# A change to a kernel

A Trainium2 kernel in Tile. Each change is traced through the code before it is run; then its result is given, and at the end why.

## The inputs

From the reference program:

~~~python
D_MODEL = 2048
BATCH = 1
SEQ = 256
DEPTH = 2
MLA_HEADS = 8
MLA_NOPE = 128
MLA_ROPE = 64
MLA_QK = MLA_NOPE + MLA_ROPE
MLA_V = 128
MLA_Q_RANK = 512
MLA_KV_RANK = 512
MLA_WIDTH = MLA_HEADS * MLA_V
ROPE_THETA = 10000.0
Q_BLOCK = 128
SGU_GROUPS = 8
SGU_CHUNK = 128
SGU_WIDTH = 1024
SGU_GROUP_DIM = SGU_WIDTH // SGU_GROUPS
GLA_HEADS = 4
GLA_DK = 128
GLA_DV = 256
GLA_GATE_RANK = 16
GLA_TAU = 16.0
GLA_CHUNK = 128
GLA_WIDTH = GLA_HEADS * GLA_DV
N_BRANCH = 3
BRANCH_WIDTH = 1024
EPS = 1e-6
IN_SIZES = (MLA_Q_RANK, MLA_KV_RANK, MLA_ROPE, MLA_WIDTH,
            SGU_WIDTH, SGU_WIDTH, SGU_WIDTH,
            GLA_HEADS * GLA_DK, GLA_HEADS * GLA_DK, GLA_WIDTH, GLA_GATE_RANK, GLA_WIDTH,
            N_BRANCH * D_MODEL)
IN_COLS = sum(IN_SIZES)
IN_SPLITS = tuple(int(c) for c in np.cumsum(IN_SIZES)[:-1])
kernel_name = "hybrid_mla_sgu_gla_gated_merge"
_drawn_inputs = setup_inputs
def setup_inputs(seed: int = 0) -> dict:
    key = jax.random.key(seed)
    ks = jax.random.split(key, 20)
    f32 = jnp.float32
    def nrm(k, shape, fan_in, mult=1.0):
        return jax.random.normal(k, shape, f32) * (fan_in ** -0.5) * mult
    def gain(k, shape):
        return 1.0 + 0.02 * jax.random.normal(k, shape, f32)
    x = jax.random.normal(ks[0], (BATCH, SEQ, D_MODEL), f32)
    offset = jax.random.randint(ks[1], (BATCH, 1), 0, SEQ, dtype=jnp.int32)
    positions = (offset + jnp.arange(SEQ, dtype=jnp.int32)[None, :]).astype(jnp.int32)
    return {
        "x": x,
        "positions": positions,
        "norm_g": gain(ks[2], (DEPTH, D_MODEL)),
        "w_in": nrm(ks[3], (DEPTH, D_MODEL, IN_COLS), D_MODEL),
        "mla_cq_norm": gain(ks[4], (DEPTH, MLA_Q_RANK)),
        "mla_ckv_norm": gain(ks[5], (DEPTH, MLA_KV_RANK)),
        "mla_w_uq": nrm(ks[6], (DEPTH, MLA_Q_RANK, MLA_HEADS * MLA_QK), MLA_Q_RANK),
        "mla_w_ukv": nrm(ks[7], (DEPTH, MLA_KV_RANK, MLA_HEADS * (MLA_NOPE + MLA_V)), MLA_KV_RANK),
        "mla_q_norm": gain(ks[8], (DEPTH, MLA_QK)),
        "mla_k_norm": gain(ks[9], (DEPTH, MLA_QK)),
        "sgu_v_norm": gain(ks[10], (DEPTH, SGU_WIDTH)),
        "sgu_w_s": nrm(ks[11], (DEPTH, SGU_GROUPS, SGU_CHUNK, SGU_CHUNK), SGU_CHUNK),
        "sgu_b_s": 1.0 + 0.02 * jax.random.normal(ks[12], (DEPTH, SGU_GROUPS, SGU_CHUNK), f32),
        "gla_w_a2": nrm(ks[13], (DEPTH, GLA_GATE_RANK, GLA_HEADS * GLA_DK), GLA_GATE_RANK),
        "gla_b_a": 0.1 * jax.random.normal(ks[14], (DEPTH, GLA_HEADS * GLA_DK), f32),
        "gla_o_norm": gain(ks[15], (DEPTH, GLA_DV)),
        "w_branch": nrm(ks[16], (DEPTH, N_BRANCH, BRANCH_WIDTH, D_MODEL), BRANCH_WIDTH),
        "w_out": nrm(ks[17], (DEPTH, D_MODEL, D_MODEL), D_MODEL, 0.5),
    }
def setup_inputs(seed=0):
    import zlib
    import numpy as np
    out = dict(_drawn_inputs(seed))
    spreads = {}
    factors = {'norm_g': 4.987,
     'mla_cq_norm': 8.0,
     'mla_ckv_norm': 8.0,
     'mla_q_norm': 8.0,
     'mla_k_norm': 8.0,
     'sgu_v_norm': 8.0,
     'sgu_b_s': 8.0,
     'gla_b_a': 5.994,
     'gla_o_norm': 8.0}
    for name, (base, spread) in spreads.items():
        noise = np.random.default_rng([zlib.crc32(name.encode()), seed]).standard_normal(out[name].shape)
        drawn = base * np.exp(spread * noise) if base else spread * noise
        out[name] = __import__('jax').numpy.asarray(drawn.astype(out[name].dtype))
    for name, factor in factors.items():
        out[name] = (out[name] * factor).astype(out[name].dtype)
    return out
~~~

## The kernel

This version passes the check below. Parts that the changes do not touch are left out, as marked.

~~~python
from contextlib import ExitStack
import numpy as np
import concourse.bass as bass
import concourse.tile as tile
from concourse import mybir
from concourse._compat import with_exitstack
F32 = mybir.dt.float32
F32R = mybir.dt.float32r
I32 = mybir.dt.int32
AF = mybir.ActivationFunctionType
ALU = mybir.AluOpType
AX = mybir.AxisListType
P = 128
D = 2048
S = 256
NT = 2
DEPTH = 2
KT = D // P
NH = 8
EPS = 1e-6
SCALE = 192.0 ** -0.5
NEG = -3.0e38
GELU_C0 = 0.7978845608028654
GELU_C1 = 0.044715
SPLIT_OFF = 6000
_COL = dict(cq=0, ckv=512, kr=1024, za=1088, u=2112, v=3136, zb=4160, qc=5184, kc=5696,
            vc=6208, ar=7232, zc=7248, gate=8272)
class Weights:
    def __init__(self, nc, tc, pools, big, small):
        self.nc, self.tc = nc, tc
        self.raw, self.hi, self.lo = pools
        self.big, self.small = big, small
        self.nb = self.ns = 0
    def chunk(self, kts, ncols):
        nc, n = self.nc, kts * ncols
        if ncols == 512:
            src = self.big[self.nb]
            self.nb += 1
        else:
            src = self.small[self.ns]
            self.ns += 1
        step = 512 if ncols == 512 and self.nb <= 2 else n
        with self.tc.high_priority(offset=SPLIT_OFF):
            raw = self.raw.tile([P, 1024], F32, tag="wraw", name="wraw")
            hi = self.hi.tile([P, 1024], F32R, tag="whi", name="whi")
            lo = self.lo.tile([P, 1024], F32R, tag="wlo", name="wlo")
# ... lines 47 to 53 left out
def trunk(ctx: ExitStack, tc: tile.TileContext, a, out, taps=None):
    nc = tc.nc
    pool = lambda name, bufs, **k: ctx.enter_context(tc.tile_pool(name=name, bufs=bufs, **k))
    const = pool("const", 1)
    wraw, whi, wlo = pool("wraw", 4), pool("whi", 3), pool("wlo", 3)
    k8, k4, k2 = pool("k8", 12), pool("k4", 8), pool("k2", 5)
    sm = pool("sm", 2)
# ... lines 61 to 63 left out
    def t8(name, dt=F32):
        return k8.tile([P, 2048], dt, tag="k8", name=name)
    def t4(name, dt=F32):
        return k4.tile([P, 1024], dt, tag="k4", name=name)
    def t2(name, dt=F32):
        return k2.tile([P, 512], dt, tag="k2", name=name)
    def ts(name, n=16, bufs=None):
        return sm.tile([P, n], F32, tag=f"s_{name}", name=name, bufs=bufs)
    def pA(name="pA"):
        return psA.tile([P, 512], F32, tag="pA", name=name)
    def pB(name="pB"):
        return psB.tile([P, 512], F32, tag="pB", name=name)
    act = nc.scalar.activation
    V = nc.vector
    def load(name, shape, dt=F32):
        t = const.tile(list(shape), dt, name=f"c_{name}")
        nc.scalar.dma_start(t, a[name])
        return t
    neghalf = const.tile([P, 16], F32, name="neghalf")
    nc.gpsimd.memset(neghalf, -0.5)
    first_in = const.tile([P, 64 + S], F32, name="first_in")
    with tc.high_priority(offset=3 * SPLIT_OFF):
        act(const.tile([P, 16], F32, name="warm"), neghalf, AF.Tanh)
        nc.scalar.dma_start(first_in, a["gx"][:, 0:64 + S])
    gains = first_in[:, 0:64].rearrange("p (l i) -> p l i", l=DEPTH)
    def gain(l, i, n=1):
        return gains[:, l, i:i + n]
    def rsqrt(ss, n, inv, name):
        m = ts(f"m_{name}")
        V.tensor_scalar(m[:, :n], ss, inv, EPS, ALU.mult, ALU.add)
        r = ts(f"r_{name}")
        nc.gpsimd.tensor_tensor(r[:, :n], m[:, :n], neghalf[:, :n], ALU.pow)
        return r[:, :n]
    tabs = const.tile([P, DEPTH, 2, 2, NT, 64], F32, name="tabs")
    def rotary_tables():
        posf = const.tile([P, NT], F32, name="posf")
        V.tensor_copy(posf, pos_i)
        ang = const.tile([P, NT, 32], F32, name="ang")
        for t in range(NT):
            V.tensor_scalar(ang[:, t, :], invf, posf[:, t:t + 1], None, ALU.mult)
        turns = const.tile([P, NT, 32], F32, name="turns")
        BIG = 12582912.0
# ... lines 106 to 108 left out
        for bits in (8, 8, 8):
            e = int(np.floor(np.log2(two_pi)))
            c = np.floor(two_pi * 2.0 ** (bits - 1 - e)) / 2.0 ** (bits - 1 - e)
            parts.append(float(c))
            two_pi -= c
        parts.append(float(np.float32(two_pi)))
        for c in parts:
            V.scalar_tensor_tensor(ang, turns, -c, ang, ALU.mult, ALU.add)
        PI_LO = 3.1415925
        V.tensor_scalar(ang, ang, PI_LO, -PI_LO, ALU.min, ALU.max)
        sin = const.tile([P, NT, 32], F32, name="sin")
        cos = const.tile([P, NT, 32], F32, name="cos")
        act(sin, ang, AF.Sin)
        act(cos, ang, AF.Sin, scale=0.5)
        V.tensor_tensor(cos, cos, cos, ALU.mult)
        V.tensor_scalar(cos, cos, -2.0, 1.0, ALU.mult, ALU.add)
        for l in range(DEPTH):
            for j in range(2):
                g = rope_g[:, l, j, :]
                b = lambda s: g[:, s:s + 32].unsqueeze(1).broadcast_to([P, NT, 32])
                V.tensor_tensor(tabs[:, l, j, 0, :, 0:32], cos, b(0), ALU.mult)
                V.tensor_tensor(tabs[:, l, j, 0, :, 32:64], cos, b(32), ALU.mult)
                V.scalar_tensor_tensor(tabs[:, l, j, 1, :, 0:32], sin, -1.0, b(32), ALU.mult, ALU.mult)
                V.tensor_tensor(tabs[:, l, j, 1, :, 32:64], sin, b(0), ALU.mult)
    W = Weights(nc, tc, (wraw, whi, wlo), a["w_big"], a["w_small"])
    work, pending = [], set()
    def step():
        while work:
            try:
                next(work[0])
                return
            except StopIteration:
                work.pop(0)
    def pause(n):
        for _ in range(n):
            yield
    def finish():
        while work:
            step()
    def block(lhs, kts, before=None):
        acc = [pA(f"acc{t}") for t in range(NT)]
        for kt in range(0, kts, 2):
# ... lines 151 to 164 left out
    def narrow_block(lhs, kts, ncols):
        acc = pA("accT")
        for kt in range(0, kts, 8):
            hs, ls = W.chunk(8, ncols)
            for k, (wh, wl) in enumerate(zip(hs, ls)):
                xh, xl, of = lhs[kt + k]
                o = acc[0:ncols, 0:S]
                nc.tensor.matmul(o, wh, xh, start=kt + k == 0, stop=False)
                nc.tensor.matmul(o, wh, xl, start=False, stop=False)
                nc.tensor.matmul(o, wl, xh, start=False, stop=kt + k == kts - 1)
                step()
        return acc
    def split(hi, lo, src, scale):
        act(hi, src, AF.Copy, scale=scale)
        V.scalar_tensor_tensor(lo, src, scale, hi.bitcast(F32), ALU.mult, ALU.subtract)
    def hl(tiles):
        v = [(t.rearrange("p (h k s) -> p h k s", h=2, k=4), id(t)) for t in tiles]
        return [(t[:, 0, k, :], t[:, 1, k, :], of) for t, of in v for k in range(4)]
    def transpose2(src, b):
        p = pB("ptr")
        for k in range(2):
            for t in range(NT):
                nc.tensor.transpose(p[:, k * S + t * P:k * S + (t + 1) * P],
                                    src[:, t, (b + k) * P:(b + k + 1) * P], ident)
        return p
    def transpose_split(src, scale, name):
        dst = t8(name, F32R)
        pending.add(id(dst))
        dv = dst.rearrange("p (h k s) -> p h (k s)", h=2, k=4)
        def steps():
            yield from pause(4)
            for kk in range(0, 4, 2):
                p = transpose2(src, kk)
                if callable(scale):
                    for k in range(2):
                        c = slice((kk + k) * S, (kk + k + 1) * S)
                        split(dv[:, 0, c], dv[:, 1, c], p[:, k * S:(k + 1) * S], scale(kk + k))
                else:
                    c = slice(kk * S, (kk + 2) * S)
                    split(dv[:, 0, c], dv[:, 1, c], p, scale)
                if kk == 2:
                    pending.discard(id(dst))
                yield
        work.append(steps())
        return dst
# ... lines 210 to 212 left out
    def first_input(j, k0, k1):
        dv = xT[j].rearrange("p (h k s) -> p h k s", h=2, k=4)
        if (j, k0) == (0, 0):
            raw = first_in[:, 64:]
        else:
            raw = t4("xTraw")
            nc.scalar.dma_start(raw[:, k0 * S:k1 * S], a["gx"][:, 64 + (4 * j + k0) * S:64 + (4 * j + k1) * S])
        for k in range(k0, k1):
            split(dv[:, 0, k, :], dv[:, 1, k, :], raw[:, k * S:(k + 1) * S], gain(0, 4 * j + k))
    with tc.high_priority(offset=2 * SPLIT_OFF):
        first_input(0, 0, 1)
    def next_input(kt):
        for at, which in ((0, (0, 1, 4)), (2, (1, 0, 4)), (6, (2, 0, 4)), (10, (3, 0, 4))):
            if kt == at:
                with tc.high_priority(offset=SPLIT_OFF):
                    first_input(*which)
    ident = load("ident", (P, P))
    mask = load("mask", (P, 256))
    tri = load("tri", (P, P))
    lvl = load("lvl", (P, 7, 64), I32)
    invf = load("invf", (P, 32))
    pos_i = load("pos", (P, NT), I32)
    rope_g = load("rope_g", (P, DEPTH, 2, 64))
    tri16 = const.tile([P, P], F32, name="tri16")
    V.tensor_scalar(tri16, tri, 1.0 / 16.0, None, ALU.mult)
    x1 = [dram.tile([S, 512], F32, name=f"x1_{nb}") for nb in range(4)]
    for l in range(DEPTH):
        lhs = hl(xT)
        first = block(lhs, KT, next_input if l == 0 else None)
        if l == 0:
            ssx = ts("ssx")
            for t in range(NT):
                x0 = t8("x0")
                nc.sync.dma_start(x0, a["x"][t * P:(t + 1) * P, :])
                for j in range(4):
                    junk = t2("junk")
                    act(junk, x0[:, j * 512:(j + 1) * 512], AF.Square, accum_out=ssx[:, t * 4 + j:t * 4 + j + 1])
        ssr = ts("ssr")
        V.tensor_reduce(ssr[:, :NT], ssx[:, 0:8].rearrange("p (t j) -> p t j", t=NT), AX.X, ALU.add)
        r = rsqrt(ssr[:, :NT], NT, 1.0 / D, "x")
        rs = ts("rs", 16)
# ... lines 254 to 263 left out
        for j in range(2):
            acc = first if j == 0 else block(lhs, KT)
            for t in range(NT):
                junk = t2("junk")
                act(junk, acc[t], AF.Square, scale=col(r, t), accum_out=ssc[:, 2 * j + t:2 * j + t + 1])
                act(cl[j][:, t, :], acc[t], AF.Copy, scale=col(r, t))
        rc = rsqrt(ssc[:, 0:4], 4, 1.0 / 512, "c")
        cT = [transpose_split(cl[j], lambda k, j=j: gain(l, 16 + 4 * j + k), f"cT{j}") for j in range(2)]
        if l == 0:
            rotary_tables()
        acc = narrow_block(lhs, KT, 80)
        kaT = t2("kaT")
        V.tensor_copy(kaT[0:80, 0:S], acc[0:80, 0:S])
        kr = ts("kr", 128, 1)
        ar = ts("ar", 32)
        sskr = ts("sskr")
        arT = sm.tile([32, S], F32, tag="arT", name="arT", bufs=1)
        V.memset(arT, 1.0)
        wa = sm.tile([17, 512], F32, tag="wa", name="wa", bufs=1)
        nc.gpsimd.dma_start(wa, a["w_a"][l])
        la = t4("la").rearrange("p (t c) -> p t c", t=NT)
        def decay():
            yield from pause(2)
            pk = pB("pk")
            for t in range(NT):
                o = pk[:, t * P:t * P + 80]
                nc.tensor.transpose(o, kaT[0:80, t * P:(t + 1) * P], ident[0:80, 0:80])
                junk = t2("junk")
                act(junk[:, 0:64], o[:, 0:64], AF.Square, scale=col(r, t), accum_out=sskr[:, t:t + 1])
                act(kr[:, t * 64:(t + 1) * 64], o[:, 0:64], AF.Copy, scale=col(r, t))
                act(ar[:, t * 16:(t + 1) * 16], o[:, 64:80], AF.Copy, scale=col(r, t))
            yield from pause(3)
            p = pB("par")
            for t in range(NT):
                nc.tensor.transpose(p[0:16, t * P:(t + 1) * P], ar[:, t * 16:(t + 1) * 16], ident)
            V.tensor_copy(arT[0:16, :], p[0:16, 0:S])
            yield from pause(3)
            for t in range(NT):
                p = pB("pz")
                nc.tensor.matmul(p, arT[0:17, t * P:(t + 1) * P], wa, start=True, stop=True)
                e = t2("e")
                act(e, p, AF.Abs)
                act(e, e, AF.Exp, scale=-1.0)
                act(e, e, AF.Ln, bias=1.0)
                V.scalar_tensor_tensor(la[:, t, :], p, 0.0, e, ALU.min, ALU.subtract)
                yield
        work.append(decay())
        def gate_silu(dst):
            for j in range(2):
                acc = block(lhs, KT)
                for t in range(NT):
                    th = t2("th")
                    act(th, acc[t], AF.Tanh, scale=col(scal["half"], t))
                    V.scalar_tensor_tensor(dst[:, t, j * 512:(j + 1) * 512], th, 1.0, acc[t],
                                           ALU.add, ALU.mult)
# ... lines 319 to 349 left out
        rqs = ts("rqs")
        V.tensor_scalar(rqs, rq, SCALE, None, ALU.mult)
        def rotate(dst, tmp, src, j, shape):
            TA, TB = tabs[:, l, j, 0], tabs[:, l, j, 1]
            bc = lambda T, s, n: T[:, :, s:s + n].unsqueeze(2).broadcast_to([P, NT, shape, n])
            V.tensor_tensor(dst, src, bc(TA, 0, 64), ALU.mult)
            V.tensor_tensor(tmp[:, :, :, 0:32], src[:, :, :, 32:64], bc(TB, 0, 32), ALU.mult)
            V.tensor_tensor(tmp[:, :, :, 32:64], src[:, :, :, 0:32], bc(TB, 32, 32), ALU.mult)
            V.tensor_tensor(dst, dst, tmp, ALU.add)
# ... lines 359 to 379 left out
        def attention():
            yield from pause(16)
            for b in range(0, NH, 2):
                act(qTn[:, b * S:(b + 2) * S], transpose2(qn, b), AF.Copy, scale=qkg)
                yield
                V.tensor_copy(kTn[:, b * S:(b + 2) * S], transpose2(kn, b))
                yield
                if b % 4 == 0:
                    act(qTr[:, b // 2 * S:(b // 2 + 2) * S], transpose2(qrr3, b // 2), AF.Copy)
                    yield
                    V.tensor_copy(kTr[:, b // 2 * S:(b // 2 + 2) * S], transpose2(krs3, b // 2))
                    yield
            def scores(i, h0):
                nk = (i + 1) * P
                p = pB("psc")
                mx = ts("mx", 4)
                out = []
                for h in (h0, h0 + 1):
                    o = p[:, (h - h0) * 256:(h - h0) * 256 + nk]
                    nc.tensor.matmul(o, qTn[:, h * S + i * P:h * S + (i + 1) * P], kTn[:, h * S:h * S + nk],
                                     start=True, stop=False)
                    rr, c = slice((h % 2) * 64, (h % 2) * 64 + 64), (h // 2) * S
                    nc.tensor.matmul(o, qTr[rr, c + i * P:c + (i + 1) * P], kTr[rr, c:c + nk],
                                     start=False, stop=True)
                    s = sm.tile([P, 256], F32, tag="s_sm", name="smx", bufs=6)
                    V.tensor_tensor_reduce(s[:, :nk], o, mask[:, 256 - nk:256], 1.0, NEG, ALU.add, ALU.max,
                                           mx[:, h - h0:h - h0 + 1])
                    out.append(s)
                    yield
                nb = ts("nbias", 4)
                V.scalar_tensor_tensor(nb[:, 0:2], mx[:, 0:2], -1.0, rqs[:, i * 8 + h0:i * 8 + h0 + 2],
                                       ALU.mult, ALU.mult)
                for h in (h0, h0 + 1):
                    s = out[h - h0]
                    act(s[:, :nk], s[:, :nk], AF.Exp, bias=nb[:, h - h0:h - h0 + 1],
                        scale=rqs[:, i * 8 + h:i * 8 + h + 1], accum_out=lsum[:, i * 8 + h:i * 8 + h + 1])
                return out
            pairs = [(i, h) for i in range(NT) for h in range(0, NH, 2)]
            yield from pause(4)
            ahead = yield from scores(*pairs[0])
            yield from pause(4)
            for n, (i, h0) in enumerate(pairs):
                sms = ahead
                if n + 1 < len(pairs):
                    ahead = yield from scores(*pairs[n + 1])
                nk, hh = (i + 1) * P, h0 // 4 * 4
                pts = []
                for s in sms:
                    pt = pB("ppt")
                    for j in range(i + 1):
                        nc.tensor.transpose(pt[:, j * P:(j + 1) * P], s[:, j * P:(j + 1) * P], ident)
                    pT = sm.tile([P, 256], F32, tag="s_pT", name="pT", bufs=3)
                    V.tensor_copy(pT[:, :nk], pt[:, :nk])
                    pts.append(pT)
                    yield
                if h0 == hh:
                    po = pB("ppv")
                for h, pT in zip((h0, h0 + 1), pts):
                    for j in range(i + 1):
                        nc.tensor.matmul(po[:, (h - hh) * P:(h - hh + 1) * P], pT[:, j * P:(j + 1) * P],
                                         vv[:, j, h * P:(h + 1) * P], start=j == 0, stop=j == i)
                    yield
                if h0 > hh:
                    rl = ts("rl", 8)
                    V.reciprocal(rl[:, 0:4], lsum[:, i * 8 + hh:i * 8 + hh + 4])
                    V.tensor_scalar(rl[:, 0:4], rl[:, 0:4], col(r, i), None, ALU.mult)
                    for h in range(hh, hh + 4):
                        c = slice(h * P, (h + 1) * P)
                        V.scalar_tensor_tensor(ya[:, i, c], po[:, (h - hh) * P:(h - hh + 1) * P],
                                               rl[:, h - hh:h - hh + 1], sza[:, i, c], ALU.mult, ALU.mult)
        work.append(attention())
        qk = t8("qk").rearrange("p (j t c) -> p j t c", j=2, t=NT)
        for j in range(2):
            acc = block(lhs, KT)
# ... lines 454 to 468 left out
        AT = t4("AT")
        ATv = AT.rearrange("p (h c s) -> p h c s", h=4, c=NT)
        V.tensor_tensor(ATv, ident.unsqueeze(1).unsqueeze(1).broadcast_to([P, 4, NT, P]),
                        dg.rearrange("p (c h) -> p h c", c=NT).unsqueeze(3).broadcast_to([P, 4, NT, P]), ALU.mult)
        bT = t4("bT")
        qkT = t8("qkT").rearrange("p (j n) -> p j n", j=2)
        S0 = t2("S0")
        yc = t8("yc").rearrange("p (t c) -> p t c", t=NT)
        def gla():
            yield from pause(4)
            for hp in range(2):
                p = pB("pb")
                for hq in range(2):
                    for c in range(NT):
                        h = hp * 2 + hq
                        nc.tensor.matmul(p[:, hq * S + c * P:hq * S + (c + 1) * P], la[:, c, h * P:(h + 1) * P],
                                         tri16, start=True, stop=True)
                act(bT[:, hp * 512:(hp + 1) * 512], p, AF.Copy)
                yield
            for j in range(2):
                for hp in range(2):
                    act(qkT[:, j, hp * 512:(hp + 1) * 512], transpose2(qk[:, j], hp * 2), AF.Copy)
                    yield
            def factors(lv):
                half = P >> lv
                X = t4("X")
                n = 1024 // (2 * half)
                v = lambda ap: ap.rearrange("p (n two j) -> p n two j", two=2, j=half)
                b4, x4 = v(bT), v(X)
                ref = b4[:, :, 0, half - 1:half].broadcast_to([P, n, half])
                V.tensor_tensor(x4[:, :, 0, :], ref, b4[:, :, 0, :], ALU.subtract)
                if lv == 0:
                    act(x4[:, :, 0, :], x4[:, :, 0, :], AF.Exp)
                    act(x4[:, :, 1, :], b4[:, :, 1, :], AF.Exp)
                else:
                    V.tensor_tensor(x4[:, :, 1, :], b4[:, :, 1, :], ref, ALU.subtract)
                    act(X, X, AF.Exp)
                V.tensor_tensor(x4[:, :, 0, :], x4[:, :, 0, :], v(qkT[:, 1])[:, :, 0, :], ALU.mult)
                V.tensor_tensor(x4[:, :, 1, :], x4[:, :, 1, :], v(qkT[:, 0])[:, :, 1, :], ALU.mult)
                return X, v
            ahead = factors(0)
            for lv in range(8):
                half = P >> lv
                X, v = ahead
                if lv < 7:
                    ahead = factors(lv + 1)
                yield from pause(8 if lv == 0 else 2)
                p = pB("plv")
                if lv == 0:
                    for h in range(4):
                        nc.tensor.matmul(p[:, h * P:(h + 1) * P], X[:, h * S:h * S + P],
                                         X[:, h * S + P:(h + 1) * S], start=True, stop=True)
                        yield
                    act(S0, p, AF.Copy)
                else:
                    for g in range(8):
                        xs = X[:, g * P:(g + 1) * P]
                        nc.tensor.matmul(p[:, g * 64:(g + 1) * 64], xs, v(xs)[:, :, 1, :], start=True, stop=True)
                        yield
                    nb = 64 // half
                    V.copy_predicated(
                        AT.rearrange("p (g b two j) -> p g b two j", g=8, two=2, j=half)[:, :, :, 1, :],
                        lvl[:, lv - 1, :].rearrange("p (b j) -> p b j", j=half).unsqueeze(1)
                        .broadcast_to([P, 8, nb, half]),
                        p.rearrange("p (g b j) -> p g b j", g=8, j=half))
            yield from pause(6)
            sso = ts("sso", 8)
            for c in range(NT):
                pos = []
                for hp in range(2):
                    p = pB("po")
                    for hq in range(2):
                        h = hp * 2 + hq
                        o = p[:, hq * 256:(hq + 1) * 256]
                        if c == 1:
                            nc.tensor.matmul(o, S0[:, h * P:(h + 1) * P], vc[:, 0, h * 256:(h + 1) * 256],
                                             start=True, stop=False)
                        nc.tensor.matmul(o, ATv[:, h, c, :], vc[:, c, h * 256:(h + 1) * 256],
                                         start=c == 0, stop=True)
                        junk = t2("junk")
                        act(junk[:, 0:256], o, AF.Square, accum_out=sso[:, c * 4 + h:c * 4 + h + 1])
                        yield
# ... lines 551 to 554 left out
                for h in range(4):
                    cc = slice(h * 256, (h + 1) * 256)
                    V.scalar_tensor_tensor(yc[:, c, cc], pos[h // 2][:, (h % 2) * 256:(h % 2 + 1) * 256],
                                           ror[:, h:h + 1], szc[:, c, cc], ALU.mult, ALU.mult)
        work.append(gla())
        og = ts("og", 2)
        V.tensor_scalar(og, gain(l, 26, 2), 0.5, None, ALU.mult)
        def gelu(dst, acc, t):
            g2 = t2("g2")
            act(g2, acc[t], AF.Square, scale=col(r, t))
            V.tensor_scalar(g2, g2, GELU_C1, 1.0, ALU.mult, ALU.add)
            V.tensor_tensor(g2, g2, acc[t], ALU.mult)
            act(g2, g2, AF.Tanh, scale=col(scal["c0"], t))
            V.scalar_tensor_tensor(dst, g2, 1.0, acc[t], ALU.add, ALU.mult)
        vg = t4("vg")
        nc.gpsimd.dma_start(vg, a["v_g"][l])
        wsT = t4("wsT")
        nc.gpsimd.dma_start(wsT, a["w_sT"][l])
        ws3 = wsT.rearrange("p (g t) -> p g t", g=8)
        V.tensor_tensor(ws3, ws3, tri.unsqueeze(1).broadcast_to([P, 8, P]), ALU.mult)
        bs = ts("bs", 8)
        nc.gpsimd.dma_start(bs, a["b_sT"][l])
        vn = t8("vn").rearrange("p (t c) -> p t c", t=NT)
        ssv = ts("ssv", 8)
        for j in range(2):
            acc = block(lhs, KT)
            for t in range(NT):
                dst = vn[:, t, j * 512:(j + 1) * 512]
                gelu(dst, acc, t)
                junk = t2("junk")
                act(junk, dst, AF.Square, scale=col(scal["half"], t), accum_out=ssv[:, t * 2 + j:t * 2 + j + 1])
        sv = ts("sv", 8)
        V.tensor_tensor(sv[:, 0:2], ssv[:, 0:4:2], ssv[:, 1:4:2], ALU.add)
        rv = rsqrt(sv[:, 0:2], 2, 1.0 / 1024, "v")
        rvh = ts("rvh", 2)
        V.tensor_tensor(rvh, rv, scal["half"], ALU.mult)
        for t in range(NT):
            V.scalar_tensor_tensor(vn[:, t, :], vn[:, t, :], rvh[:, t:t + 1], vg, ALU.mult, ALU.mult)
# ... lines 593 to 597 left out
        for j in range(2):
            acc = block(lhs, KT)
            for t in range(NT):
                th = t2("th")
                act(th, acc[t], AF.Tanh, scale=col(scal["half"], t))
                V.scalar_tensor_tensor(th, th, 1.0, acc[t], ALU.add, ALU.mult)
                d = uz[:, t, j * 512:(j + 1) * 512]
                V.scalar_tensor_tensor(d, d, col(scal["uz"], t), th, ALU.mult, ALU.mult)
        def mix():
            yield from pause(4)
            for t in range(NT):
                for gg in range(0, 8, 4):
                    p = pB("pmx")
                    for g in range(gg, gg + 4):
                        nc.tensor.matmul(p[:, (g - gg) * P:(g - gg + 1) * P], ws3[:, g, :],
                                         vn[:, t, g * P:(g + 1) * P], start=True, stop=True)
                        yield
                    for g in range(gg, gg + 4):
                        d = uz[:, t, g * P:(g + 1) * P]
                        V.scalar_tensor_tensor(d, p[:, (g - gg) * P:(g - gg + 1) * P], bs[:, g:g + 1], d,
                                               ALU.add, ALU.mult)
        finish()
        yT[2] = [transpose_split(yc[:, :, j * 512:(j + 1) * 512], lambda k: og[:, k % 2:k % 2 + 1], f"yTc{j}")
                 for j in range(2)]
        work.append(mix())
        gates = {}
        def gate_block(nb):
            for b in range(3):
                acc = block(lhs, KT)
                th = t4(f"gate{b}").rearrange("p (t c) -> p t c", t=NT)
                for t in range(NT):
                    act(th[:, t, :], acc[t], AF.Tanh, scale=col(scal["half"], t))
                gates[nb, b] = th
        mT = []
        def merge_block(nb):
            m = t4("merged").rearrange("p (t c) -> p t c", t=NT)
            for b in range(3):
                acc = block(hl(yT[b]), 8)
                g = gates.pop((nb, b))
                for t in range(NT):
                    if b == 0:
                        V.scalar_tensor_tensor(m[:, t, :], g[:, t, :], 1.0, acc[t], ALU.add, ALU.mult)
                    else:
                        V.scalar_tensor_tensor(g[:, t, :], g[:, t, :], 1.0, acc[t], ALU.add, ALU.mult)
                        V.tensor_tensor(m[:, t, :], m[:, t, :], g[:, t, :], ALU.add)
            mT.append(transpose_split(m, 0.5, f"mT{nb}"))
# ... lines 644 to 656 left out
        for nb in range(4):
# ... lines 658 to 672 left out
def _lay_out(i):
    g = {k: np.asarray(v) for k, v in i.items()}
    big, small = [], []
    def tiles(w, kts):
        k, n = w.shape
        return w.reshape(k // (kts * P), kts, P, n).transpose(0, 2, 1, 3).reshape(-1, P, kts * n)
    def put(w):
        for c in range(0, w.shape[1], 512):
            big.append(tiles(w[:, c:c + 512], 2))
    for l in range(DEPTH):
        w = g["w_in"][l]
        sec = lambda nm, n, o=0: w[:, _COL[nm] + o:_COL[nm] + o + n]
        put(sec("cq", 1024))
        small.append(tiles(np.concatenate([sec("kr", 64), sec("ar", 16)], 1), 8))
        put(sec("za", 1024))
        uq = g["mla_w_uq"][l].reshape(512, 8, 192)
        put(np.concatenate([uq[:, :, :128].reshape(512, 1024), uq[:, :, 128:].reshape(512, 512)], 1))
        ukv = g["mla_w_ukv"][l].reshape(512, 8, 2, 128)
        put(np.ascontiguousarray(ukv.transpose(0, 2, 1, 3)).reshape(512, 2048))
        for nm in ("qc", "kc"):
            put(sec(nm, 512))
        for nm in ("vc", "zc", "v", "u", "zb"):
            put(sec(nm, 1024))
        gate = lambda nb: [put(sec("gate", 512, b * D + nb * 512)) for b in range(3)]
        branch = lambda nb: [put(g["w_branch"][l, b][:, nb * 512:(nb + 1) * 512]) for b in range(3)]
        for f, nb in ((gate, 0), (gate, 1), (branch, 0), (gate, 2), (branch, 1), (gate, 3), (branch, 2), (branch, 3)):
            f(nb)
        put(g["w_out"][l])
    x = g["x"][0]
    kt = lambda v: v.reshape(-1, P).T
    gains = np.zeros((P, DEPTH, 32), np.float32)
    for l in range(DEPTH):
        gains[:, l, 0:16] = kt(g["norm_g"][l])
        gains[:, l, 16:20] = kt(g["mla_cq_norm"][l])
# ... lines 707 to 709 left out
        gains[:, l, 26:28] = kt(g["gla_o_norm"][l])
    rope_g = np.stack([np.stack([g["mla_q_norm"][l, 128:], g["mla_k_norm"][l, 128:]]) for l in range(DEPTH)])
    rep = lambda v: np.ascontiguousarray(np.broadcast_to(v, (P,) + v.shape))
    idx = np.arange(P)
    lvl = np.zeros((P, 7, 64), np.int32)
    for lv in range(1, 8):
        h = P >> lv
        q = np.arange(64) // h
        lvl[:, lv - 1, :] = (idx[:, None] // (2 * h) == q[None, :]) & (idx[:, None] % (2 * h) < h)
    mask = np.zeros((P, 256), np.float32)
    mask[:, 128:][idx[:, None] < idx[None, :]] = NEG
    return {
        "w_big": np.concatenate(big), "w_small": np.concatenate(small),
        "x": x, "gx": np.concatenate([gains.reshape(P, 64), x.T.reshape(KT, P, S).transpose(1, 0, 2).reshape(P, KT * S)], 1),
        "rope_g": rep(rope_g), "pos": np.ascontiguousarray(g["positions"].reshape(NT, P).T),
        "ident": np.eye(P, dtype=np.float32), "mask": mask,
        "tri": (idx[:, None] <= idx[None, :]).astype(np.float32), "lvl": lvl,
        "invf": rep((1.0 / (10000.0 ** (np.arange(0, 64, 2, dtype=np.float32) / np.float32(64)))).astype(np.float32)),
        "w_a": np.concatenate([g["gla_w_a2"], g["gla_b_a"][:, None, :]], 1),
        "v_g": np.stack([rep(g["sgu_v_norm"][l]) for l in range(DEPTH)]),
        "w_sT": np.ascontiguousarray(g["sgu_w_s"].transpose(0, 3, 1, 2)).reshape(DEPTH, P, 1024),
        "b_sT": np.ascontiguousarray(g["sgu_b_s"].transpose(0, 2, 1)),
    }
def build(nc, arrays):
    aps = {n: nc.dram_tensor(f"in_{n}", v.shape, mybir.dt.from_np(v.dtype), kind="ExternalInput").ap()
           for n, v in arrays.items()}
    out = nc.dram_tensor("out_0", (S, D), F32, kind="ExternalOutput").ap()
    with tile.TileContext(nc) as tc:
        trunk(tc, aps, out)
def kernel(**inputs):
    import concourse.bacc as bacc
    from concourse.bass_utils import run_bass_kernel_spmd
    arrays = _lay_out(inputs)
    nc = bacc.Bacc("TRN2", target_bir_lowering=False, num_devices=1)
    build(nc, arrays)
    r = run_bass_kernel_spmd(nc, [{f"in_{n}": v for n, v in arrays.items()}], core_ids=[0])
    return r.results[0]["out_0"].reshape(1, S, D)
~~~

## The check

Each version is built for the chip and then run in the instruction-level simulator with its race detector on. The run must end, and the outputs must be finite and agree with the reference within bounds. A version can fail by a data race, a semaphore race, a deadlock, NaN or inf, wrong values, a read of memory that it has not written, or a refusal by the build. The simulator fills memory that was never written with NaN and refuses most reads of bytes that still belong to an earlier tile. Tile gives a tile its slot at its first write; tiles of one tag take their slots in the order in which the code first writes them, while other ready work may be reordered; a deadlock over slots is found when the kernel is built.

## Change 1, to the kernel above

~~~diff
--- before.py
+++ after.py
@@ -23,6 +23,7 @@
 GELU_C0 = 0.7978845608028654
 GELU_C1 = 0.044715
 SPLIT_OFF = 6000
+_ROWS = np.concatenate([np.arange(P), np.arange(S - 1, P - 1, -1)])
 _COL = dict(cq=0, ckv=512, kr=1024, za=1088, u=2112, v=3136, zb=4160, qc=5184, kc=5696,
             vc=6208, ar=7232, zc=7248, gate=8272)
 class Weights:
@@ -122,6 +123,9 @@
         act(cos, ang, AF.Sin, scale=0.5)
         V.tensor_tensor(cos, cos, cos, ALU.mult)
         V.tensor_scalar(cos, cos, -2.0, 1.0, ALU.mult, ALU.add)
+        rg = t2("rope_g")[:, 0:256]
+        nc.scalar.dma_start(rg, a["rope_g"])
+        rope_g = rg.rearrange("p (l j d) -> p l j d", l=DEPTH, j=2)
         for l in range(DEPTH):
             for j in range(2):
                 g = rope_g[:, l, j, :]
@@ -227,14 +231,11 @@
                 with tc.high_priority(offset=SPLIT_OFF):
                     first_input(*which)
     ident = load("ident", (P, P))
-    mask = load("mask", (P, 256))
-    tri = load("tri", (P, P))
-    lvl = load("lvl", (P, 7, 64), I32)
+    mask = load("mask", (P, 384))
+    tri = load("tri", (P, NT, P))
+    lvl = load("lvl", (P, 7, P), I32)
     invf = load("invf", (P, 32))
     pos_i = load("pos", (P, NT), I32)
-    rope_g = load("rope_g", (P, DEPTH, 2, 64))
-    tri16 = const.tile([P, P], F32, name="tri16")
-    V.tensor_scalar(tri16, tri, 1.0 / 16.0, None, ALU.mult)
     x1 = [dram.tile([S, 512], F32, name=f"x1_{nb}") for nb in range(4)]
     for l in range(DEPTH):
         lhs = hl(xT)
@@ -279,7 +280,7 @@
         sskr = ts("sskr")
         arT = sm.tile([32, S], F32, tag="arT", name="arT", bufs=1)
         V.memset(arT, 1.0)
-        wa = sm.tile([17, 512], F32, tag="wa", name="wa", bufs=1)
+        wa = t2("wa")[0:17, :]
         nc.gpsimd.dma_start(wa, a["w_a"][l])
         la = t4("la").rearrange("p (t c) -> p t c", t=NT)
         def decay():
@@ -394,27 +395,29 @@
                 p = pB("psc")
                 mx = ts("mx", 4)
                 out = []
-                for h in (h0, h0 + 1):
-                    o = p[:, (h - h0) * 256:(h - h0) * 256 + nk]
+                for h in (h0, h0 + 2):
+                    o = p[:, (h - h0) // 2 * 256:(h - h0) // 2 * 256 + nk]
                     nc.tensor.matmul(o, qTn[:, h * S + i * P:h * S + (i + 1) * P], kTn[:, h * S:h * S + nk],
                                      start=True, stop=False)
                     rr, c = slice((h % 2) * 64, (h % 2) * 64 + 64), (h // 2) * S
                     nc.tensor.matmul(o, qTr[rr, c + i * P:c + (i + 1) * P], kTr[rr, c:c + nk],
                                      start=False, stop=True)
+                    yield
+                for h in (h0, h0 + 2):
+                    o = p[:, (h - h0) // 2 * 256:(h - h0) // 2 * 256 + nk]
                     s = sm.tile([P, 256], F32, tag="s_sm", name="smx", bufs=6)
-                    V.tensor_tensor_reduce(s[:, :nk], o, mask[:, 256 - nk:256], 1.0, NEG, ALU.add, ALU.max,
-                                           mx[:, h - h0:h - h0 + 1])
+                    V.tensor_tensor_reduce(s[:, :nk], o, mask[:, i * P:i * P + nk], 1.0, NEG, ALU.add, ALU.max,
+                                           mx[:, (h - h0) // 2:(h - h0) // 2 + 1])
                     out.append(s)
-                    yield
                 nb = ts("nbias", 4)
-                V.scalar_tensor_tensor(nb[:, 0:2], mx[:, 0:2], -1.0, rqs[:, i * 8 + h0:i * 8 + h0 + 2],
+                V.scalar_tensor_tensor(nb[:, 0:2], mx[:, 0:2], -1.0, rqs[:, i * 8 + h0:i * 8 + h0 + 3:2],
                                        ALU.mult, ALU.mult)
-                for h in (h0, h0 + 1):
-                    s = out[h - h0]
-                    act(s[:, :nk], s[:, :nk], AF.Exp, bias=nb[:, h - h0:h - h0 + 1],
+                for k, h in enumerate((h0, h0 + 2)):
+                    s = out[k]
+                    act(s[:, :nk], s[:, :nk], AF.Exp, bias=nb[:, k:k + 1],
                         scale=rqs[:, i * 8 + h:i * 8 + h + 1], accum_out=lsum[:, i * 8 + h:i * 8 + h + 1])
                 return out
-            pairs = [(i, h) for i in range(NT) for h in range(0, NH, 2)]
+            pairs = [(i, h) for i in range(NT) for h in (0, 1, 4, 5)]
             yield from pause(4)
             ahead = yield from scores(*pairs[0])
             yield from pause(4)
@@ -423,20 +426,20 @@
                 if n + 1 < len(pairs):
                     ahead = yield from scores(*pairs[n + 1])
                 nk, hh = (i + 1) * P, h0 // 4 * 4
-                pts = []
-                for s in sms:
-                    pt = pB("ppt")
+                pt = pB("ppt")
+                for k, s in enumerate(sms):
                     for j in range(i + 1):
-                        nc.tensor.transpose(pt[:, j * P:(j + 1) * P], s[:, j * P:(j + 1) * P], ident)
-                    pT = sm.tile([P, 256], F32, tag="s_pT", name="pT", bufs=3)
-                    V.tensor_copy(pT[:, :nk], pt[:, :nk])
-                    pts.append(pT)
+                        nc.tensor.transpose(pt[:, k * nk + j * P:k * nk + (j + 1) * P], s[:, j * P:(j + 1) * P], ident)
                     yield
+                pT = sm.tile([P, 512], F32, tag="s_pT", name="pT", bufs=2)
+                V.tensor_copy(pT[:, :2 * nk], pt[:, :2 * nk])
+                yield from pause(2)
                 if h0 == hh:
                     po = pB("ppv")
-                for h, pT in zip((h0, h0 + 1), pts):
+                for h in (h0, h0 + 2):
                     for j in range(i + 1):
-                        nc.tensor.matmul(po[:, (h - hh) * P:(h - hh + 1) * P], pT[:, j * P:(j + 1) * P],
+                        k = (h - h0) // 2 * nk + j * P
+                        nc.tensor.matmul(po[:, (h - hh) * P:(h - hh + 1) * P], pT[:, k:k + P],
                                          vv[:, j, h * P:(h + 1) * P], start=j == 0, stop=j == i)
                     yield
                 if h0 > hh:
@@ -482,55 +485,57 @@
                     for c in range(NT):
                         h = hp * 2 + hq
                         nc.tensor.matmul(p[:, hq * S + c * P:hq * S + (c + 1) * P], la[:, c, h * P:(h + 1) * P],
-                                         tri16, start=True, stop=True)
-                act(bT[:, hp * 512:(hp + 1) * 512], p, AF.Copy)
+                                         tri[:, c, :], start=True, stop=True)
+                act(bT[:, hp * 512:(hp + 1) * 512], p, AF.Copy, scale=1.0 / 16.0)
                 yield
             for j in range(2):
                 for hp in range(2):
                     act(qkT[:, j, hp * 512:(hp + 1) * 512], transpose2(qk[:, j], hp * 2), AF.Copy)
                     yield
+            q3, k3, b3 = (v.rearrange("p (h c s) -> p h c s", h=4, c=NT) for v in (qkT[:, 0], qkT[:, 1], bT))
             def factors(lv):
+                X = t4("X").rearrange("p (j h s) -> p j h s", j=2, h=4)
+                if lv == 0:
+                    V.tensor_tensor(X[:, 0], b3[:, :, 0, P - 1:P].broadcast_to([P, 4, P]), b3[:, :, 0, :], ALU.subtract)
+                    act(X[:, 0], X[:, 0], AF.Exp)
+                    act(X[:, 1], b3[:, :, 1, :], AF.Exp)
+                    V.tensor_tensor(X[:, 0], X[:, 0], k3[:, :, 0, :], ALU.mult)
+                    V.tensor_tensor(X[:, 1], X[:, 1], q3[:, :, 1, :], ALU.mult)
+                    return X
                 half = P >> lv
-                X = t4("X")
-                n = 1024 // (2 * half)
-                v = lambda ap: ap.rearrange("p (n two j) -> p n two j", two=2, j=half)
-                b4, x4 = v(bT), v(X)
-                ref = b4[:, :, 0, half - 1:half].broadcast_to([P, n, half])
-                V.tensor_tensor(x4[:, :, 0, :], ref, b4[:, :, 0, :], ALU.subtract)
-                if lv == 0:
-                    act(x4[:, :, 0, :], x4[:, :, 0, :], AF.Exp)
-                    act(x4[:, :, 1, :], b4[:, :, 1, :], AF.Exp)
-                else:
-                    V.tensor_tensor(x4[:, :, 1, :], b4[:, :, 1, :], ref, ALU.subtract)
-                    act(X, X, AF.Exp)
-                V.tensor_tensor(x4[:, :, 0, :], x4[:, :, 0, :], v(qkT[:, 1])[:, :, 0, :], ALU.mult)
-                V.tensor_tensor(x4[:, :, 1, :], x4[:, :, 1, :], v(qkT[:, 0])[:, :, 1, :], ALU.mult)
-                return X, v
+                v = lambda ap: ap.rearrange("p h (b two i) -> p h b two i", two=2, i=half)
+                XK, XQ = v(X[:, 0]), v(X[:, 1])
+                for c in range(NT):
+                    b5 = v(b3[:, :, c, :])
+                    at = b5[:, :, :, c, 0 if c else half - 1:1 if c else half]
+                    ref = at.broadcast_to([P, 4, P // (2 * half), half])
+                    V.tensor_tensor(XK[:, :, :, c, :], ref, b5[:, :, :, c, :], ALU.subtract)
+                    V.tensor_tensor(XQ[:, :, :, 1 - c, :], b5[:, :, :, 1 - c, :], ref, ALU.subtract)
+                act(X, X, AF.Exp)
+                for c in range(NT):
+                    V.tensor_tensor(XK[:, :, :, c, :], XK[:, :, :, c, :], v(k3[:, :, c, :])[:, :, :, c, :], ALU.mult)
+                    V.tensor_tensor(XQ[:, :, :, 1 - c, :], XQ[:, :, :, 1 - c, :], v(q3[:, :, c, :])[:, :, :, 1 - c, :],
+                                    ALU.mult)
+                return X
             ahead = factors(0)
             for lv in range(8):
-                half = P >> lv
-                X, v = ahead
+                X = ahead
                 if lv < 7:
                     ahead = factors(lv + 1)
-                yield from pause(8 if lv == 0 else 2)
+                yield from pause(8 if lv == 0 else 4)
                 p = pB("plv")
+                for h in range(4):
+                    nc.tensor.matmul(p[:, h * P:(h + 1) * P], X[:, 0, h, :], X[:, 1, h, :], start=True, stop=True)
+                    yield
                 if lv == 0:
-                    for h in range(4):
-                        nc.tensor.matmul(p[:, h * P:(h + 1) * P], X[:, h * S:h * S + P],
-                                         X[:, h * S + P:(h + 1) * S], start=True, stop=True)
-                        yield
                     act(S0, p, AF.Copy)
-                else:
-                    for g in range(8):
-                        xs = X[:, g * P:(g + 1) * P]
-                        nc.tensor.matmul(p[:, g * 64:(g + 1) * 64], xs, v(xs)[:, :, 1, :], start=True, stop=True)
-                        yield
-                    nb = 64 // half
-                    V.copy_predicated(
-                        AT.rearrange("p (g b two j) -> p g b two j", g=8, two=2, j=half)[:, :, :, 1, :],
-                        lvl[:, lv - 1, :].rearrange("p (b j) -> p b j", j=half).unsqueeze(1)
-                        .broadcast_to([P, 8, nb, half]),
-                        p.rearrange("p (g b j) -> p g b j", g=8, j=half))
+                    continue
+                half = P >> lv
+                v = lambda ap: ap.rearrange("p h (b two i) -> p h b two i", two=2, i=half)
+                m = v(lvl[:, lv - 1:lv, :].broadcast_to([P, 4, P]))
+                for c in range(NT):
+                    V.copy_predicated(v(ATv[:, :, c, :])[:, :, :, 1 - c, :], m[:, :, :, 1 - c, :],
+                                      v(p.rearrange("p (h s) -> p h s", h=4))[:, :, :, 1 - c, :])
             yield from pause(6)
             sso = ts("sso", 8)
             for c in range(NT):
@@ -568,11 +573,12 @@
             V.scalar_tensor_tensor(dst, g2, 1.0, acc[t], ALU.add, ALU.mult)
         vg = t4("vg")
         nc.gpsimd.dma_start(vg, a["v_g"][l])
-        wsT = t4("wsT")
+        wsT = t8("wsT")
         nc.gpsimd.dma_start(wsT, a["w_sT"][l])
-        ws3 = wsT.rearrange("p (g t) -> p g t", g=8)
-        V.tensor_tensor(ws3, ws3, tri.unsqueeze(1).broadcast_to([P, 8, P]), ALU.mult)
-        bs = ts("bs", 8)
+        ws3 = wsT.rearrange("p (t g s) -> p t g s", t=NT, g=8)
+        for t in range(NT):
+            V.tensor_tensor(ws3[:, t], ws3[:, t], tri[:, t:t + 1, :].broadcast_to([P, 8, P]), ALU.mult)
+        bs = ts("bs", 16)
         nc.gpsimd.dma_start(bs, a["b_sT"][l])
         vn = t8("vn").rearrange("p (t c) -> p t c", t=NT)
         ssv = ts("ssv", 8)
@@ -609,12 +615,12 @@
                 for gg in range(0, 8, 4):
                     p = pB("pmx")
                     for g in range(gg, gg + 4):
-                        nc.tensor.matmul(p[:, (g - gg) * P:(g - gg + 1) * P], ws3[:, g, :],
+                        nc.tensor.matmul(p[:, (g - gg) * P:(g - gg + 1) * P], ws3[:, t, g, :],
                                          vn[:, t, g * P:(g + 1) * P], start=True, stop=True)
                         yield
                     for g in range(gg, gg + 4):
                         d = uz[:, t, g * P:(g + 1) * P]
-                        V.scalar_tensor_tensor(d, p[:, (g - gg) * P:(g - gg + 1) * P], bs[:, g:g + 1], d,
+                        V.scalar_tensor_tensor(d, p[:, (g - gg) * P:(g - gg + 1) * P], bs[:, t * 8 + g:t * 8 + g + 1], d,
                                                ALU.add, ALU.mult)
         finish()
         yT[2] = [transpose_split(yc[:, :, j * 512:(j + 1) * 512], lambda k: og[:, k % 2:k % 2 + 1], f"yTc{j}")
@@ -698,7 +704,7 @@
         for f, nb in ((gate, 0), (gate, 1), (branch, 0), (gate, 2), (branch, 1), (gate, 3), (branch, 2), (branch, 3)):
             f(nb)
         put(g["w_out"][l])
-    x = g["x"][0]
+    x = g["x"][0][_ROWS]
     kt = lambda v: v.reshape(-1, P).T
     gains = np.zeros((P, DEPTH, 32), np.float32)
     for l in range(DEPTH):
@@ -711,24 +717,25 @@
     rope_g = np.stack([np.stack([g["mla_q_norm"][l, 128:], g["mla_k_norm"][l, 128:]]) for l in range(DEPTH)])
     rep = lambda v: np.ascontiguousarray(np.broadcast_to(v, (P,) + v.shape))
     idx = np.arange(P)
-    lvl = np.zeros((P, 7, 64), np.int32)
+    lvl = np.zeros((P, 7, P), np.int32)
     for lv in range(1, 8):
         h = P >> lv
-        q = np.arange(64) // h
-        lvl[:, lv - 1, :] = (idx[:, None] // (2 * h) == q[None, :]) & (idx[:, None] % (2 * h) < h)
-    mask = np.zeros((P, 256), np.float32)
-    mask[:, 128:][idx[:, None] < idx[None, :]] = NEG
+        lvl[:, lv - 1, :] = (idx[:, None] // (2 * h) == idx // (2 * h)) & (idx[:, None] // h != idx // h)
+    mask = np.zeros((P, 384), np.float32)
+    mask[:, 0:128][idx[:, None] < idx] = NEG
+    mask[:, 256:384][idx[:, None] > idx] = NEG
+    w_s, b_s = g["sgu_w_s"], g["sgu_b_s"]
     return {
         "w_big": np.concatenate(big), "w_small": np.concatenate(small),
         "x": x, "gx": np.concatenate([gains.reshape(P, 64), x.T.reshape(KT, P, S).transpose(1, 0, 2).reshape(P, KT * S)], 1),
-        "rope_g": rep(rope_g), "pos": np.ascontiguousarray(g["positions"].reshape(NT, P).T),
+        "rope_g": rep(rope_g.reshape(256)), "pos": np.ascontiguousarray(g["positions"][0][_ROWS].reshape(NT, P).T),
         "ident": np.eye(P, dtype=np.float32), "mask": mask,
-        "tri": (idx[:, None] <= idx[None, :]).astype(np.float32), "lvl": lvl,
+        "tri": np.stack([idx[:, None] <= idx, idx[:, None] >= idx], 1).astype(np.float32), "lvl": lvl,
         "invf": rep((1.0 / (10000.0 ** (np.arange(0, 64, 2, dtype=np.float32) / np.float32(64)))).astype(np.float32)),
         "w_a": np.concatenate([g["gla_w_a2"], g["gla_b_a"][:, None, :]], 1),
         "v_g": np.stack([rep(g["sgu_v_norm"][l]) for l in range(DEPTH)]),
-        "w_sT": np.ascontiguousarray(g["sgu_w_s"].transpose(0, 3, 1, 2)).reshape(DEPTH, P, 1024),
-        "b_sT": np.ascontiguousarray(g["sgu_b_s"].transpose(0, 2, 1)),
+        "w_sT": np.stack([w_s, w_s[:, :, ::-1, ::-1]], 1).transpose(0, 4, 1, 2, 3).reshape(DEPTH, P, 2048),
+        "b_sT": np.stack([b_s, b_s[:, :, ::-1]], 1).transpose(0, 3, 1, 2).reshape(DEPTH, P, 16),
     }
 def build(nc, arrays):
     aps = {n: nc.dram_tensor(f"in_{n}", v.shape, mybir.dt.from_np(v.dtype), kind="ExternalInput").ap()
@@ -743,4 +750,4 @@
     nc = bacc.Bacc("TRN2", target_bir_lowering=False, num_devices=1)
     build(nc, arrays)
     r = run_bass_kernel_spmd(nc, [{f"in_{n}": v for n, v in arrays.items()}], core_ids=[0])
-    return r.results[0]["out_0"].reshape(1, S, D)
+    return r.results[0]["out_0"][_ROWS].reshape(1, S, D)
~~~

### Trace

1. Hunks in order.
- `_ROWS`: rows 0..127, then 255..128.
- `rope_g` moves from `const` to a `t2` tile (tag k2, 5 slots), loaded by DMA inside `rotary_tables`.
- `mask` becomes (P,384), `tri` (P,2,P), `lvl` (P,7,P); `tri16` is removed.
- `wa` moves from its own tag to `t2("wa")[0:17, :]`.
- `scores`: head pairs (h0, h0+2), both matmul groups before both reduces in bank `psc`; new mask slice; stride-2 `rqs`.
- One `ppt` bank per pair; `pT` is [P,512], bufs 2.
- `gla`: `tri[:, c, :]` with scale 1/16; `factors` rewritten; 4 matmuls a level; two `copy_predicated` calls.
- `wsT` moves to `t8` (k8, 12 slots); `bs` is 16 wide; both are indexed by t.
- Host layouts and the output are permuted.

2. Permutation. `_ROWS[128+i] = 255-i`; position 255-i holds 255-(127-i) = 128+i, so it undoes itself on the output. `x`, `gx` and `pos` all use it.

3. Masks. For i=0 the slice is `mask[:, 0:128]`, NEG where row < column: causal. For i=1 it is `mask[:, 128:384]`: chunk 0 keys are free, chunk 1 keys get NEG where row > column. Row p is token 255-p and column k is token 255-k, which lies in the future when k < p. This agrees. `tri[:, 1]` is s >= t, so in reversed order the column sums earlier tokens plus itself. For the SGU, `w_sT[l, s, t, g, row]` with both axes flipped times `tri[:, t]` gives the causal weight; `b_sT` index `t*8+g` matches the (l, p, t, g) transpose.

4. Does the second `start=True` in `psc` spoil head h0? The Trainium skill, PSUM — Partial Sum Buffer, states that a first matmul clears the written-bits of its bank but not the data, and that matmuls complete in program order. Head h0's group ends (`stop=True`) before head h0+2's starts, so columns 0..nk-1 keep their sum. With pairs two apart, `rr` is the same 64 rows for both heads. `rqs[:, h0:h0+3:2]` gives h0 and h0+2; the last trip (i=1, h0=5) reads 13 and 15 of 16.

5. `po` with pairs h0 = 0, 1, 4, 5. At h0=0 `hh=0`, `po` is allocated, heads 0 and 2 write columns 0..127 and 256..383. At h0=1 heads 1 and 3 write 128..255 and 384..511, then `h0 > hh` reads `lsum` 0..3, all written by the two `scores` calls already traced. Each head's j-group closes before the next opens. For i=1, `pt` offsets are 0, 128, 256, 384: 512 columns, one bank; `k = (h-h0)//2*nk + j*P` reads the same offsets. The pair now takes one `pB` slot for transposes instead of two.

6. `factors(0)`. `X[:, 0]` is exp(b_last − b)·k of chunk 0; `X[:, 1]` is exp(b)·q of chunk 1, whose b is cumulative in token order. `S0[s, t]` columns follow the reversed row order of `ATv[:, h, 1, :]`.

7. `factors(lv)`, half=64. For c=0: `at` is element 63; `XK` half 0 = b63 − b (keys, ≤ 0), `XQ` half 1 = b − b63 (≤ 0). For c=1: `at` is half 1, element 0, row 64, the latest token of the earlier block; `XK` half 1 = ref − b and `XQ` half 0 = b − ref, both ≤ 0 since `la` ≤ 0. All four quarters are written before `act(X, X, AF.Exp)`, and no exponent overflows. At half=1 the slices are `0:1` for both c.

8. Packed product. Row s in half 0 is a chunk-0 key, half 1 a chunk-1 key; column half 1 is a chunk-0 query, half 0 a chunk-1 query. `lvl` is set for the same 2h block and different halves. For c=0 columns of half 1 take rows of half 0; for c=1 columns of half 0 take rows of half 1. Cross-chunk products are masked out. The diagonal comes from `dg` (lines 454 to 468 are left out).

9. Operand shapes. Each view sliced with `[:, :, :, c, :]` is [P, 4, nb, half]: three free dims. At lv=7, nb=64 and half=1. The passing `copy_predicated` had [P, 8, nb, half] with a broadcast I32 mask and one PSUM input; the new one keeps one PSUM input, and both SBUF operands start at partition 0. The mask now goes through `rearrange` after `broadcast_to`, splitting only the unit-step last dim. The Trainium skill does not say how the builder treats that; the split touches no zero-step dim.

10. `rg` in k2. It is written by its DMA and read only inside `rotary_tables`, which depends on no other k2 tile, so its slot frees. `rope_g` is now a local name defined before the loop that uses it; the printed lines show no other reader.

11. `wa` in k2: can five slots run out? After `kaT` come `wa`, then in `decay` two `junk`. `kaT` is held until the `pk` transposes, `wa` until the `pz` matmuls, and `e` is written after each. That holds two slots and leaves three for `junk`, `th` and `e`, each freed after its last access. `S0` is traced much later. No cycle forms. `wa` is written by `nc.gpsimd.dma_start(wa, ...)` over 17 partitions, the same 17 the matmul reads.

12. `wsT` in k8. It adds one live tile from its DMA to the last `mix` matmul, while k4 loses one. Visible holders then: four `xT`, `qk`, `qkT`, `yc`, `vn`, and tiles such as `szc`, `vc`, `uz` and `yT` allocated in left-out lines. `finish()` completes `gla` before the two `yTc` tiles, releasing `qk` and `qkT`. The count against 12 cannot be formed; this stays open.

13. Space per partition. Added: `mask` +512, `tri` +512, `lvl` +1792, `s_pT` 4096 − 3072 = +1024, `bs` +64. Removed: `rope_g` 1024, `tri16` 512, `wa` 2048. Net +320 bytes. The large pools take (40+96+32+10) KiB = 182,272 bytes. New `const`: 64+64+1280+4096+32+1024+512+1536+1024+3584+128+32 = 13,376, total 195,648. Visible `sm`: `smx` 6144, `pT` 4096, `arT` 1024, `kr` 512, `ar` 256, about 2,500 for small tags, near 210,200 against about 212,992. Small tags in left-out lines are unknown, so the margin is thin but not shown to be crossed.

14. Weighing. No fault was followed to a failure. Ranked risks: an SBUF refusal at a margin under 3 KiB, then a k8 slot deadlock from `wsT`, both resting on unseen lines. The riskiest new access is `act(X, X, AF.Exp)` over the packed tile, closed by the `for c in range(NT)` loop that writes `XK` half c and `XQ` half 1−c. The forecast is a pass.

Verdict before the run: it passes the check (chance of passing: 66 in 100).

### Result

The version passed the check.

## Why change 1 passed

A near version failed with a data race:

~~~text
PsumBankConflict: PSUM bank conflict (core 0): PE WRITE(psc_1554) and the earlier PE WRITE(psc_1554) both use PSUM bank 4, partitions 0-31, and nothing orders them: the earlier instruction is PE instruction #771 and engine PE is only synchronized with PE instructions through #733. PSUM collision: two Tensor Engine matmuls from different row tiles (stationary operands at SBUF partitions 0 and 64, tiling mode 64x128) write the same PSUM bank quadrant (partitions 0-127 and 0-127) without ordering. The PE array runs different row tiles of one tiling mode concurrently; on trn2 this is NRT error 1004 (PSUM_COLLISION) at 4 or more fp32 columns per matmul and silently wrong sums at 1-2 columns.
[cut]
~~~

From that version to this one (the hunks that bear on the fault; one other is left out):

~~~diff
--- before.py
+++ after.py
@@ -396,6 +396,6 @@
                 mx = ts("mx", 4)
                 out = []
-                for h in (h0, h0 + 1):
-                    o = p[:, (h - h0) * 256:(h - h0) * 256 + nk]
+                for h in (h0, h0 + 2):
+                    o = p[:, (h - h0) // 2 * 256:(h - h0) // 2 * 256 + nk]
                     nc.tensor.matmul(o, qTn[:, h * S + i * P:h * S + (i + 1) * P], kTn[:, h * S:h * S + nk],
                                      start=True, stop=False)
@@ -404,19 +404,19 @@
                                      start=False, stop=True)
                     yield
-                for h in (h0, h0 + 1):
-                    o = p[:, (h - h0) * 256:(h - h0) * 256 + nk]
+                for h in (h0, h0 + 2):
+                    o = p[:, (h - h0) // 2 * 256:(h - h0) // 2 * 256 + nk]
                     s = sm.tile([P, 256], F32, tag="s_sm", name="smx", bufs=6)
                     V.tensor_tensor_reduce(s[:, :nk], o, mask[:, i * P:i * P + nk], 1.0, NEG, ALU.add, ALU.max,
-                                           mx[:, h - h0:h - h0 + 1])
+                                           mx[:, (h - h0) // 2:(h - h0) // 2 + 1])
                     out.append(s)
                 nb = ts("nbias", 4)
-                V.scalar_tensor_tensor(nb[:, 0:2], mx[:, 0:2], -1.0, rqs[:, i * 8 + h0:i * 8 + h0 + 2],
+                V.scalar_tensor_tensor(nb[:, 0:2], mx[:, 0:2], -1.0, rqs[:, i * 8 + h0:i * 8 + h0 + 3:2],
                                        ALU.mult, ALU.mult)
-                for h in (h0, h0 + 1):
-                    s = out[h - h0]
-                    act(s[:, :nk], s[:, :nk], AF.Exp, bias=nb[:, h - h0:h - h0 + 1],
+                for k, h in enumerate((h0, h0 + 2)):
+                    s = out[k]
+                    act(s[:, :nk], s[:, :nk], AF.Exp, bias=nb[:, k:k + 1],
                         scale=rqs[:, i * 8 + h:i * 8 + h + 1], accum_out=lsum[:, i * 8 + h:i * 8 + h + 1])
                 return out
-            pairs = [(i, h) for i in range(NT) for h in range(0, NH, 2)]
+            pairs = [(i, h) for i in range(NT) for h in (0, 1, 4, 5)]
             yield from pause(4)
             ahead = yield from scores(*pairs[0])
~~~

The easiest place to break was bank `psc` in `scores`. Each head's rope matmul takes a 64-row stationary operand, `rr = slice((h % 2) * 64, (h % 2) * 64 + 64)`, so even heads use SBUF partitions 0 to 63 and odd heads 64 to 127: two row tiles. The Trainium skill, PSUM — Partial Sum Buffer, states that TensorE writes from different row tiles must not reach one bank together and that software must order them.

In the original kernel both parities shared the bank. What likely protected them was `V.tensor_tensor_reduce` reading `o` between the two heads: the next head's write waited on that VectorE read, which waited on the earlier matmul. This change moves both reduces after both matmul groups, which removes that wait.

The line that keeps it right is `for h in (h0, h0 + 2)` with `pairs` over `(0, 1, 4, 5)`. The pairs are heads 0/2, 1/3, 4/6 and 5/7, so `h % 2` is equal within a bank and both rope matmuls use one row tile.

The near version kept `(h0, h0 + 1)`. Its message reports two PE writes to `psc_1554`, stationary operands at partitions 0 and 64, tiling mode 64x128, unordered: likely the two `qTr`/`kTr` matmuls. Message and skill page agree. A chip run of this version: not run.

The trace in hindsight. The forecast was right. The deciding fact is in step 4, "`rr` is the same 64 rows for both heads", but the step argued only about written-bits and program order, never the row-tile rule, and step 14 named `act(X, X, AF.Exp)` as the riskiest access instead of `psc`.

Step 13 counts sizes in steps of 32 bytes a partition without saying so ("`bs` +64", two 32-byte entries in the `const` sum). The printed code does not show the padding; at 128 bytes a partition the net would be +256 and the `const` sum 13,696.

Steps 8, 12 and 13 rested on left-out lines. The pass settles the k8 slot count, the SBUF margin and the rearranged broadcast mask of step 9 for the build and simulator.

To carry over. When a change removes or moves a PSUM read that stood between two matmul groups in one bank, check the start partitions of their stationary operands: matmuls with fewer than 128 rows in one tiling mode, from different row tiles and writing the same bank quadrant, need separate banks, a wait or an explicit drain between them, or the same row tile.
